# A change to a kernel

A Trainium2 kernel in raw Bass. Each change is traced through the code before it is run; then its result is given, and at the end why.

## The inputs

From the reference program:

~~~python
D_MODEL = 1024
BATCH = 1
SEQ = 512
DEPTH = 2
MEM_LEN = 256
N_MIXERS = 2
N_A = (DEPTH + N_MIXERS - 1) // N_MIXERS
N_B = DEPTH // N_MIXERS
ROPE_THETA = 10000.0
NORM_EPS = 1e-6
DA_HEADS = D_MODEL // 128
DA_QK_DIM = 64
DA_V_DIM = 2 * DA_QK_DIM
DA_Q_BLOCK = 128
DB_PAIRS = ((128, 1), (512, 4), (2048, 16))
DB_SLOTS = 8
DB_HEAD_DIM = 128
DB_Q_BLOCK = 64
XA_HEADS = 4
XA_HEAD_DIM = D_MODEL // XA_HEADS
D_FF = 4 * D_MODEL
kernel_name = 'hybrid_diff_dilated_encoder'
_drawn_inputs = setup_inputs
def setup_inputs(seed: int = 0) -> dict:
    key = jax.random.key(seed)
    ks = jax.random.split(key, 24)
    def gain(k, shape):
        return 1.0 + 0.05 * jax.random.normal(k, shape, jnp.float32)
    def weight(k, shape, fan_in):
        return jax.random.normal(k, shape, jnp.float32) * (fan_in ** -0.5)
    D = D_MODEL
    da_w = DA_HEADS * DA_V_DIM
    db_w = len(DB_PAIRS) * DB_SLOTS * DB_HEAD_DIM
    xa_w = XA_HEADS * XA_HEAD_DIM
    x = jax.random.normal(ks[0], (BATCH, SEQ, D), jnp.float32)
    mem = jax.random.normal(ks[1], (BATCH, MEM_LEN, D), jnp.float32)
    positions = (jnp.arange(SEQ, dtype=jnp.int32)[None, :]
                 + jax.random.randint(ks[2], (BATCH, 1), 0, 1024, dtype=jnp.int32))
    return {
        'x': x,
        'mem': mem,
        'positions': positions,
        'mix_pre_g': gain(ks[3], (DEPTH, D)),
        'mix_post_g': gain(ks[4], (DEPTH, D)),
        'da_w_qkv': weight(ks[5], (N_A, D, 3 * da_w), D),
        'da_lambda': 0.1 * jax.random.normal(ks[6], (N_A, 4, DA_QK_DIM), jnp.float32),
        'da_subln_g': gain(ks[7], (N_A, DA_V_DIM)),
        'da_w_o': weight(ks[8], (N_A, da_w, D), da_w),
        'db_w_qkv': weight(ks[9], (N_B, D, 3 * db_w), D),
        'db_w_o': weight(ks[10], (N_B, DB_SLOTS * DB_HEAD_DIM, D), DB_SLOTS * DB_HEAD_DIM),
        'xa_pre_g': gain(ks[11], (DEPTH, D)),
        'mem_g': gain(ks[12], (DEPTH, D)),
        'xa_wq': weight(ks[13], (DEPTH, D, xa_w), D),
        'xa_wkv': weight(ks[14], (DEPTH, D, 2 * xa_w), D),
        'xa_wo': weight(ks[15], (DEPTH, xa_w, D), xa_w),
        'xa_post_g': gain(ks[16], (DEPTH, D)),
        'ffn_pre_g': gain(ks[17], (DEPTH, D)),
        'w_up': weight(ks[18], (DEPTH, D, D_FF), D),
        'w_down': weight(ks[19], (DEPTH, D_FF, D), D_FF),
        'ffn_post_g': gain(ks[20], (DEPTH, D)),
    }
def setup_inputs(seed=0):
    import zlib
    import numpy as np
    out = dict(_drawn_inputs(seed))
    spreads = {}
    factors = {}
    for name, (base, spread) in spreads.items():
        noise = np.random.default_rng([zlib.crc32(name.encode()), seed]).standard_normal(out[name].shape)
        drawn = base * np.exp(spread * noise) if base else spread * noise
        out[name] = __import__('jax').numpy.asarray(drawn.astype(out[name].dtype))
    for name, factor in factors.items():
        out[name] = (out[name] * factor).astype(out[name].dtype)
    return out
~~~

## The kernel

This version passes the check below. Parts that the changes do not touch are left out, as marked.

~~~python
import math
from contextlib import ExitStack
import numpy as np
import concourse.bass as bass
from concourse import mybir
D = 1024
S = 512
MEM = 256
P = 128
KT = D // P
NB = 512
EPS = 1e-6
THETA = 10000.0
DA_HEADS, DA_DQ = 8, 64
LAMBDA_INIT = 0.8 - 0.6 * math.exp(-0.3 * 0)
GROUPS, DB_DH = 3, 128
HALF = 4
DIL = 4
RADIUS = 64
XA_HEADS, XA_DH = 4, 256
XB = XA_DH // P
FF = 4 * D
CHUNKS = FF // D
# ... lines 24 to 28 left out
    for at, dh in ((0, DA_DQ), (2, DB_DH)):
# ... lines 30 to 42 left out
def numbered(names, sizes):
    at, n = {}, 0
    for name, size in zip(names, sizes):
        at[name] = n
        n += size
    return at, n
UNITS, TOTAL_UNITS = numbered(
    ["qkv0", "o0", "kv0", "xq0", "xo0", "ff0", "qkv1a", "qkv1b", "o1", "kv1", "xq1", "xo1", "ff1"],
    [6, 2, 4, 2, 2, 4 * CHUNKS, 3 * GROUPS, 3 * GROUPS, 2, 4, 2, 2, 4 * CHUNKS])
SPLIT_NAMES = ["pre0", "o0", "mem0", "xpre0", "xo0", "fpre0", "ff0", "pre1", "o1", "mem1", "xpre1", "xo1",
               "fpre1", "ff1"]
SPLITS, _ = numbered(SPLIT_NAMES, [KT * CHUNKS if n.startswith("ff") else KT for n in SPLIT_NAMES])
STAGED_NAMES = [n for n in SPLIT_NAMES if n not in ("o0", "xo0", "o1", "xo1")]
STAGED, _ = numbered(STAGED_NAMES, [KT * CHUNKS if n.startswith("ff") else KT for n in STAGED_NAMES])
STAT_NAMES = ["pre0", "mem0", "mix0", "xpre0", "xa0", "fpre0", "ff0",
              "pre1", "mem1", "mix1", "xpre1", "xa1", "fpre1", "ff1"]
# ... lines 59 to 66 stand in the diff
    return before + (POOLED[name] - 1 if k is None else k)
def stat_bank(name):
    return 4 * (STAT_BEFORE[name] % 2) + 3
def banks_out(u, m, ii=0, nb=4):
    return ii * 4 + (4 * (u // 2) + (m + 1) * (4 // nb))
def residue(ap, r):
    return ap.rearrange("p (l r) -> p r l", r=DIL)[:, r]
def build(nc, x, mem, positions, gains, consts, lam, subln_g, da_w_qkv, da_w_o, db_w_qkv, db_w_o,
# ... lines 75 to 78 left out
    AX = mybir.AxisListType
    def tiles(w):
        return w.rearrange("(r a p) (n c) -> r n p a c", a=2, p=P, c=NB)
    with ExitStack() as ctx:
        def sb(name, shape, dt=f32, scope=ctx):
            return scope.enter_context(nc.sbuf_tensor(name, shape, dt))
        def sem(name):
            return ctx.enter_context(nc.semaphore(name))
        x_sb = sb("x_sb", [P, KT, S])
        y_sb = sb("y_sb", [P, KT, S])
        act_hi = sb("act_hi", [P, KT, S], f32r)
        act_lo = sb("act_lo", [P, KT, S], f32r)
# ... lines 91 to 93 left out
        cos_sb = sb("cos_sb", [P, 1, S])
        sin_sb = sb("sin_sb", [P, 1, S])
        posf = sb("posf", [P, S])
        mask = sb("mask", [P, DIL, S + 2 * P], bf16)
        stage = sb("stage", [P, 2, S])
        half = sb("half", [P, 2, S])
        rstd = sb("rstd", [P, S])
# ... lines 101 to 103 left out
        lam_w = sb("lam_w", [P, 8])
# ... lines 105 to 110 left out
        small = sb("small", [P, 2, 8])
# ... lines 112 to 129 left out
        with ExitStack() as scope:
            xq = sb("xq", [P, KT, S], scope=scope)
# ... lines 132 to 134 left out
            mem_hi = sb("mem_hi", [P, KT, MEM], f32r, scope=scope)
            mem_lo = sb("mem_lo", [P, KT, MEM], f32r, scope=scope)
# ... lines 137 to 140 left out
        ps = ctx.enter_context(nc.psum_tensor("ps", [P, 8, NB], f32))
# ... lines 142 to 146 left out
        bank_out = [sem("bank_out0"), sem("bank_out1")]
# ... lines 148 to 158 left out
        rope_done = sem("rope_done")
# ... lines 160 to 166 left out
        tables_scaled = sem("tables_scaled")
        x_loaded = [sem(f"x_loaded{j}") for j in range(KT // 2)]
# ... lines 169 to 208 left out
        att_d = Attention("diff", DA_HEADS, S // P)
        att_l = [Attention(f"dil{h}", HALF, S // P + 2, wide=True) for h in range(2)]
        att_x = [Attention(f"cross{i}", XA_HEADS, MEM // P, narrow=True) for i in range(2)]
# ... lines 212 to 216 left out
        def _(sp):
# ... lines 218 to 236 left out
            def after_attention(layer, att):
# ... lines 238 to 250 left out
                up, down = tiles(w_up[layer]), tiles(w_down[layer])
# ... lines 252 to 278 left out
        def _(pool):
# ... lines 280 to 320 left out
            for n in range(16):
                u = UNITS["qkv0"] + n // 4
                dst = (q0 if n < 8 else k0)[:, n % 8:n % 8 + 1, :]
# ... lines 324 to 359 left out
        def _(act):
            def heads_of(g, ii=0):
                act.wait_ge(raw_loaded[g % 4], ii * 32 + 16 * (g // 4 + 1))
                if g >= 2:
                    v, j = divmod(g - 2, 4)
                    if j < 3:
                        act.wait_ge(pair_used, ii * 6 + (3 * v + j + 1))
                    else:
                        act.wait_ge(bank_done, ii * 8 + 4 * (v + 1))
                nc.scalar.activation(w_hi[:, g % 2], raw[:, g % 4], ACT.Copy).then_inc(w_hi_ready, 1)
            def unit(u, bank=None, ii=0, nb=4, between=None):
                for m in range(4):
                    if m < 2:
                        heads_of(4 * u + 2 + m, ii)
                        if between:
                            between(m)
                for m in range(4):
                    if m % 2 == 0 and u + 1 < TOTAL_UNITS:
                        heads_of(4 * u + 4 + m // 2, ii)
                    if bank and m < nb:
                        bank(m)
                    if between and m % 2 == 1:
                        between(2 + m // 2)
            def copies(u, dst, nb=4, width=NB, scale=None, squares_at=None, between=None):
                def bank(m):
                    src = ps[:, 4 * (u % 2) + m, 0:width]
                    act.wait_ge(bank_done, 4 * u + (m + 1) * (4 // nb))
                    if squares_at is not None:
                        nc.scalar.activation(sq[:, squares_at + m, 0:width], src, ACT.Square).then_inc(sq_ready, 1)
                    nc.scalar.activation(dst(m), src, ACT.Copy, scale=scale(m) if scale else 1.0
                                         ).then_inc(bank_out[u % 2], 4 // nb)
                unit(u, bank, nb=nb, between=between)
            def root(name, width=S):
                n = STATS[name]
                act.wait_ge(stat_done, n + 1)
                nc.scalar.activation(rstd[:, 0:width], ps[:, stat_bank(name), 0:width], ACT.Ln,
                                     bias=eps[:, 0:1], scale=1.0 / D).then_inc(ln_done, 1)
                act.wait_ge(ln_done, n + 1)
                nc.scalar.activation(rstd[:, 0:width], rstd[:, 0:width], ACT.Exp,
                                     scale=-0.5).then_inc(rstd_ready, 1)
# ... lines 400 to 408 stand in the diff
            def post_norm(post):
                return lambda k: act.wait_ge(x_ready, KT * post + k + 1)
            def copy_columns(first_unit, n):
# ... lines 412 to 415 left out
            def sines(layer):
                act.wait_ge(angles, 2 * layer + 1)
                s = C_SIGN1 if layer else C_SIGN0
                nc.scalar.activation(sin_sb[:, 0, :], y_sb[:, 2, :], ACT.Sin, scale=cst[:, s:s + 1]).then_inc(tables, 1)
                act.wait_ge(angles, 2 * layer + 2)
                nc.scalar.activation(cos_sb[:, 0, :], y_sb[:, 3, :], ACT.Sin).then_inc(tables, 1)
                nc.scalar.preload_act_table_set("natural_log_exp_and_others")
            def attention(a, exp, *events):
                for t in range(a.n + max(e[0] for e in events) + 1):
                    if t < a.n:
                        act.wait_ge(a.taken, t + 1)
                        if t > a.lag:
                            act.wait_ge(a.turned, t - a.lag)
                        exp(a, t)
                    if a.lag <= t < a.n + a.lag:
                        n = t - a.lag
                        act.wait_ge(a.turned, n + 1)
                        if n >= 2:
                            act.wait_ge(a.weighed, n - 1)
                        nc.scalar.activation(a.p[:, n % 2, 0:a.blocks * P], a.turned_all(n),
                                             ACT.Copy).then_inc(a.pT, 1)
                    for after, event in events:
                        h, off = divmod(t - after, a.steps)
                        if off == 0 and 1 <= h <= a.heads:
                            event(a, h - 1)
# ... lines 441 to 456 stand in the diff
            def by_column(ap):
                return ap.rearrange("p (r l) -> p r l", r=DIL)
            def dilated_to_y(a, h):
# ... lines 460 to 466 left out
            def first_half_split(k):
                def event(a, h):
                    if h == 0:
                        act.wait_ge(att_l[0].o_out, k + 1)
                        nc.scalar.activation(act_hi[:, k, :], y_sb[:, k, :], ACT.Copy).then_inc(hi_ready, 1)
                return event
            def diff_out(a, h):
# ... lines 474 to 476 left out
                nc.scalar.activation(stage[:, h % 2, :], ps[:, 6 + h % 2, :], ACT.Square).then_inc(sub_sq, 1)
                nc.scalar.activation(y_sb[:, h, :], ps[:, 6 + h % 2, :], ACT.Copy).then_inc(a.o_out, 1)
            def diff_root(a, h):
# ... lines 480 to 482 left out
                nc.scalar.activation(half[:, h % 2, :], ps[:, 5, :], ACT.Ln, bias=eps[:, 0:1],
                                     scale=1.0 / P).then_inc(sub_ln, 1)
                act.wait_ge(sub_ln, h + 1)
                nc.scalar.activation(half[:, h % 2, :], half[:, h % 2, :], ACT.Exp,
                                     scale=-0.5).then_inc(sub_rstd, 1)
            def diff_head(a, h):
                act.wait_ge(sub_y, h + 1)
                nc.scalar.activation(act_hi[:, h, :], y_sb[:, h, :], ACT.Copy).then_inc(hi_ready, 1)
            def head_split(a, h):
                act.wait_ge(a.weighed, a.steps * (h + 1))
                for b in range(XB):
                    nc.scalar.activation(act_hi[:, XB * h + b, :], ps[:, 6 + b, :], ACT.Copy).then_inc(hi_ready, 1)
            nc.scalar.preload_act_table_set("natural_log_exp_and_others")
# ... lines 496 to 502 stand in the diff
                        sines(layer)
                    if j == 1 and layer == 0:
                        act.wait_ge(lam_sums, 2)
                        nc.scalar.activation(lam_w[:, 2:4], lam_w[:, 0:2], ACT.Exp).then_inc(lam_exp, 1)
# ... lines 507 to 513 left out
            for n in range(2):
                copies(u + 4 + n, lambda m, n=n: v0[:, m, n * NB:(n + 1) * NB],
                       scale=lambda m: rstd_cols[:, m:m + 1])
            attention(att_d, exp_diff, (2, diff_out), (5, diff_root), (7, diff_head))
            for layer in range(2):
                if layer == 1:
                    for h in range(2):
                        u = UNITS["qkv1a" if h == 0 else "qkv1b"]
                        unit(u, lambda m: root("pre1") if m == 0 and h == 0 else None,
                             between=tables_between(1) if h == 0 else None)
# ... lines 524 to 530 left out
                        for g in range(GROUPS):
                            copies(u + g, lambda m, g=g: v1[:, g, m, :],
                                   scale=lambda m, g=g: rstd_cols[:, m + (DIL if g else 0):][:, 0:1])
# ... lines 534 to 546 left out
                def mem_heads(j):
                    for k in (2 * j, 2 * j + 1):
                        staged_head(f"mem{layer}", k, mem_hi, MEM)
                copies(u, lambda m: y_sb[:, m, :], squares_at=0, between=mem_squares)
                copies(u + 1, lambda m: y_sb[:, 4 + m, :], squares_at=4, between=mem_heads)
                root(f"mix{layer}")
# ... lines 553 to 566 stand in the diff
                for n in range(2):
# ... lines 568 to 574 stand in the diff
                        n = 4 * up + m
                        act.wait_ge(bank_out[(u + up) % 2], banks_out(u + up, m, c * 2))
                        act.wait_ge(hi_ready, c * KT + (split + n - 1))
                        act.wait_ge(lo_ready, c * KT + (split + n - 1))
# ... lines 579 to 595 left out
                def y_squares(j):
                    for k in (2 * j, 2 * j + 1):
                        act.wait_ge(bank_out[(v + 2 + k // 4) % 2], banks_out(v + 2 + k // 4, k % 4))
                        nc.scalar.activation(sq[:, k, :], y_sb[:, k, :], ACT.Square).then_inc(sq_ready, 1)
                unit(v + 3, between=y_squares)
# ... lines 601 to 607 stand in the diff
            def step(ins):
                nonlocal steps
                steps += 1
                ins.then_inc(dve_step, 1)
                dve.wait_ge(dve_step, steps)
            def rests_of(g, ii=0):
                dve.wait_ge(w_hi_ready, ii * 8 + (g + 1))
                nc.vector.tensor_tensor(w_lo[:, g % 2], raw[:, g % 4], w_hi[:, g % 2].bitcast(f32),
                                        ALU.subtract).then_inc(w_lo_ready, 1)
            def unit(u, bank=None, ii=0, between=None, done=2, ahead=2):
                for j in range(2):
                    if 2 + j >= done:
                        rests_of(4 * u + 2 + j, ii)
                    if between:
                        between(j)
                for m in range(4):
                    if m % 2 == 0 and u + 1 < TOTAL_UNITS:
                        rests_of(4 * u + 4 + m // 2, ii)
                    if m == 3 and ahead == 3:
                        rests_of(4 * u + 6, ii)
                    if bank:
# ... lines 629 to 638 stand in the diff
                    if n0 + m >= 2:
                        dve.wait_ge(rope_done, ii * 8 + (n0 + m - 1))
                    for at in range(0, P, swap):
                        to = at ^ swap
                        last = nc.vector.tensor_tensor(half[to:to + swap, m % 2:m % 2 + 1, :],
                                                       src[at:at + swap], sin_sb[at:at + swap], ALU.mult)
                    last.then_inc(bank_out[u % 2], 1)
                unit(u, bank, ii, **kw)
            def rest(name, k, dst_lo, hi, source):
                dve.wait_ge(hi_ready, SPLITS[name] + k + 1)
# ... lines 649 to 654 left out
            def mem_tile(layer, i):
                name = f"mem{layer}"
                if i < KT:
                    stage_free(name, i)
                    nc.vector.scalar_tensor_tensor(stage[:, i % 2, 0:MEM], mem_sb[:, i, :], gcol(layer, "mem_g", i),
                                                   rstd[:, 0:MEM], ALU.mult, ALU.mult).then_inc(staged, 1)
# ... lines 661 to 690 stand in the diff
                step(nc.vector.tensor_scalar(angle, posf[:, :], cst[:, inv:inv + 1], None, ALU.mult))
                step(nc.vector.tensor_scalar(turns, angle, 1.0 / (2 * math.pi), None, ALU.mult))
                step(nc.vector.tensor_scalar(turns, turns, 12582912.0, None, ALU.add))
# ... lines 694 to 699 left out
                nc.vector.tensor_scalar(y_sb[:, 3, :], turns, -1.0, math.pi / 2, ALU.mult, ALU.add).then_inc(angles, 1)
            def attention(a, take, probs, *events):
                mids = 0
                def mid(ins):
                    nonlocal mids
                    mids += 1
                    ins.then_inc(a.mid, 1)
                    dve.wait_ge(a.mid, mids)
                for t in range(a.n + max([1] + [e[0] for e in events]) + 1):
                    if t < a.n:
                        dve.wait_ge(a.scores, t + 1)
                        take(a, t, mid)
                    if 1 <= t <= a.n:
                        probs(a, t - 1, mid)
                    for after, event in events:
# ... lines 715 to 737 stand in the diff
                e = a.e[:, t % (a.lag + 1), 0:a.blocks * P]
                nc.vector.tensor_scalar(e, e, small[:, t % 2, 6:7], None, ALU.mult).then_inc(a.probs, 1)
            def probs_diff(a, t, mid):
                s = small[:, t % 2]
# ... lines 742 to 754 stand in the diff
            for i in range(3, KT + 2):
                renew0(i)
            def angles_between(layer):
                def between(j):
                    if j != 0:
                        return
                    if layer == 0:
                        prepare()
                    reduced_angles(layer)
                return between
            def prepare():
# ... lines 766 to 772 left out
                for n in range(2):
                    nc.vector.tensor_reduce(lam_w[:, n:n + 1], lam_sb[:, 2 * n, :], AX.X, ALU.add).then_inc(lam_sums, 1)
                dve.wait_ge(constants, 4)
                step(nc.vector.tensor_reduce(phase4[:, :], ident[:, :].rearrange("p (a b) -> p b a", b=DIL), AX.X, ALU.add))
# ... lines 777 to 786 stand in the diff
            dve.wait_ge(lam_exp, 1)
            step(nc.vector.tensor_tensor(lam_w[:, 4:5], lam_w[:, 3:4], lam_w[:, 2:3], ALU.subtract))
            step(nc.vector.tensor_scalar(lam_w[:, 5:6], lam_w[:, 4:5], -LAMBDA_INIT, None, ALU.add))
            def diff_scale(h):
                dve.wait_ge(sub_rstd, h + 1)
                nc.vector.scalar_tensor_tensor(y_sb[:, h, :], y_sb[:, h, :], subg[:, 1:2], half[:, h % 2, :],
# ... lines 793 to 799 stand in the diff
                k = HALF + h
                rest("o1", k, by_token(act_lo[:, k, :]), by_token(act_hi[:, k, :]),
                     ps[:, 6 + h % 2, :].rearrange("p (r l) -> p r l", r=DIL))
# ... lines 803 to 807 left out
            for layer in range(2):
                if layer == 1:
                    for h in range(2):
                        u = UNITS["qkv1a" if h == 0 else "qkv1b"]
                        n0 = 16 + 8 * GROUPS * h
                        def rope(kind, g, ii, **kw):
# ... lines 814 to 820 stand in the diff
                            rope(1, bass.ds(g, 1), g)
                            rope(2, bass.ds(g + 1, 1), g)
                        rope(2 * GROUPS - 1, slice(GROUPS - 1, GROUPS), 0)
# ... lines 824 to 832 left out
                def mem_rests(j):
                    if j == 0:
                        dve.wait_ge(rstd_ready, STATS[f"mem{layer}"] + 1)
                        mem_tile(layer, 0)
                    for i in (2 * j + 1, 2 * j + 2):
                        mem_tile(layer, i)
                unit(u)
# ... lines 840 to 866 stand in the diff
                        n = 4 * up + m
                        dve.wait_ge(bank_done, c * 16 + (4 * (u + up) + m + 1))
                        dve.wait_ge(staged, c * KT + (first + n - 1))
                        nc.vector.scalar_tensor_tensor(half[:, n % 2, :], ps[:, 4 * ((u + up) % 2) + m, :], 0.0,
                                                       rstd[:, :], ALU.max, ALU.mult
                                                       ).then_inc(bank_out[(u + up) % 2], 1)
# ... lines 873 to 875 left out
                def square_rest(n, c):
                    dve.wait_ge(hi_ready, c * KT + (split + n + 1))
                    nc.vector.tensor_tensor(ff_lo[:, n, :], stage[:, n % 2, :], ff_hi[:, n, :].bitcast(f32),
                                            ALU.subtract).then_inc(lo_ready, 1)
                def share_of(down, c):
                    v = u + 2 + down
                    def bank(m):
                        tile = y_sb[:, 4 * down + m, :]
                        dve.wait_ge(bank_done, c * 16 + (4 * v + m + 1))
                        dve.wait_ge(bank_out[v % 2], banks_out(v - 2, m, c * 2))
                        nc.vector.tensor_tensor(tile, ps[:, 4 * (v % 2) + m, :], tile,
                                                ALU.add).then_inc(bank_out[v % 2], 1)
                    return bank
                def first_bank(m):
                    if m == 0:
                        dve.wait_ge(rstd_ready, STATS[f"fpre{layer}"] + 1)
# ... lines 892 to 901 left out
                unit(u + 4 * c + 1, relus_of(1, c))
                square_rest(KT - 1, c)
                unit(u + 4 * c + 2, share_of(0, c))
# ... lines 905 to 911 stand in the diff
            def unit(u, hi, lo, split, ii=0, split_ii=0, tokens=None, nb=4, width=NB, last_bank=None, before=None):
                s = 4 * (u % 2)
                if u >= 2:
                    pe.wait_ge(bank_out[u % 2], ii * 4 + 4 * (u // 2))
                for j in range(4):
                    if j == 3 and before:
                        before()
                    pe.wait_ge(w_lo_ready, ii * 8 + (4 * u + j + 1))
                    for a in range(2):
                        k = 2 * j + a
                        pe.wait_ge(lo_ready, split_ii * KT + (split + k + 1))
                        for m in range(nb):
                            if last_bank and k == 0 and m == 3:
                                last_bank()
                            wh, wl = w_hi[:, j % 2, a], w_lo[:, j % 2, a]
                            if tokens is None:
                                c = slice(m * P, (m + 1) * P)
                                passes = ((wl[:, c], hi[:, k]), (wh[:, c], lo[:, k]), (wh[:, c], hi[:, k]))
                            else:
                                th, tl = tokens(hi[:, k], m), tokens(lo[:, k], m)
                                passes = ((tl, wh), (th, wl), (th, wh))
                            for n, (left, right) in enumerate(passes):
                                last = nc.tensor.matmul(ps[:, s + m, 0:width], left, right,
                                                        start=(k == 0 and n == 0), stop=(k == KT - 1 and n == 2))
                            if k == KT - 1:
                                last.then_inc(bank_done, 4 // nb)
                    if j < 3:
                        last.then_inc(pair_used, 1)
            def natural(ap, m):
                return ap[:, m * P:(m + 1) * P]
            def statistic(name, part=None, squares=sq):
                v, width = STAT_BEFORE[name], squares.shape[-1]
                bank = ps[:, stat_bank(name), 0:width]
                if part != 1:
                    if v >= 2:
                        pe.wait_ge(bank_out[v % 2], 4 * (v // 2))
                    pe.wait_ge(sq_summed, summed(name))
                    last = nc.tensor.matmul(bank, ones[:, :], squares[:, 0, :], start=True, stop=(part is None))
                if part == 1:
                    for k in range(4, KT):
                        pe.wait_ge(sq_ready, KT * STATS[name] + k + 1)
                        last = nc.tensor.matmul(bank, ones[:, :], squares[:, k, :], start=False, stop=(k == KT - 1))
                if part != 0:
                    last.then_inc(stat_done, 1)
            def sums_read(name):
                return lambda: pe.wait_ge(ln_done, STATS[name] + 1)
# ... lines 958 to 966 left out
            def attention(a, scores, scores_read, per_step, weigh, o_free, head_stat=None):
                for t in range(a.n + a.lag + 3):
                    if t < a.n:
                        if t >= a.depth:
                            pe.wait_ge(scores_read, per_step * (t - a.depth + 1))
                        scores(t // a.steps, t % a.steps, t).then_inc(a.scores, 1)
                    if a.lag <= t < a.n + a.lag:
                        n = t - a.lag
                        pe.wait_ge(a.probs, n + 1)
                        copied = n if a.single else n - 1
                        if copied > 0:
                            pe.wait_ge(a.pT, copied)
                        for b in range(a.blocks):
                            last = nc.tensor.transpose(a.turn_banks(n, b),
                                                       a.e[:, n % (a.lag + 1), b * P:(b + 1) * P], ident[:, :])
                        last.then_inc(a.turned, 1)
                    if a.lag < t <= a.n + a.lag:
                        n = t - a.lag - 1
                        pe.wait_ge(a.pT, n + 1)
                        if n % a.steps == 0:
                            o_free(n // a.steps)
                        weigh(n // a.steps, n % a.steps, n).then_inc(a.weighed, 1)
                    h, off = divmod(t - 4, a.steps)
                    if head_stat and off == 0 and 1 <= h <= a.heads:
                        head_stat(h - 1)
# ... lines 992 to 995 left out
                return o_free
            def p_of(a, n, b):
                return a.p[:, n % 2, b * P:(b + 1) * P]
# ... lines 999 to 1006 stand in the diff
                unit(u + 4 + n, act_hi, act_lo, SPLITS["pre0"], tokens=natural, last_bank=read if n == 0 else None)
            pe.wait_ge(rope_done, 16)
            for n in range(2):
                pe.wait_ge(bank_out[(u + 4 + n) % 2], banks_out(u + 4 + n, 3))
# ... lines 1011 to 1027 left out
            attention(att_d, scores_diff, att_d.exps, 2, weigh_diff, o_read(att_d), head_stat)
            pe.wait_ge(att_d.o_out, DA_HEADS)
            for layer in range(2):
                if layer == 1:
# ... lines 1032 to 1039 stand in the diff
                        unit(u + 2 * GROUPS - 1, act_hi, act_lo, split)
                        read = columns(u + 2 * GROUPS, 2) if h == 0 else None
                        for g in range(GROUPS):
                            unit(u + 2 * GROUPS + g, act_hi, act_lo, split, tokens=natural if g == 0 else residue,
                                 last_bank=read if g == 0 else None)
                        pe.wait_ge(rope_done, 16 + 8 * GROUPS * (h + 1))
                        for g in range(GROUPS):
                            v = u + 2 * GROUPS + g
                            pe.wait_ge(bank_out[v % 2], banks_out(v, 3))
# ... lines 1049 to 1066 left out
                        else:
                            def o_split(head):
                                if head >= 2:
                                    pe.wait_ge(lo_ready, SPLITS["o1"] + HALF + head - 1)
                            attention(att_l[h], scores_dilated, att_l[h].taken, 1, weigh_dilated, o_split)
                o = UNITS[f"o{layer}"]
                split = SPLITS[f"o{layer}"]
# ... lines 1074 to 1077 left out
                statistic(f"mix{layer}", 1)
                u = UNITS[f"kv{layer}"]
                split = SPLITS[f"mem{layer}"]
# ... lines 1081 to 1091 stand in the diff
                def scores_cross(h, s, t):
                    v, m = divmod(XB * h + XB - 1, 4)
                    pe.wait_ge(bank_out[(u + v) % 2], banks_out(u + v, m))
# ... lines 1095 to 1105 left out
                def split_read(h):
                    if h >= 1:
                        pe.wait_ge(lo_ready, SPLITS[f"xo{layer}"] + XB * h)
# ... lines 1109 to 1111 left out
                unit(u, act_hi, act_lo, SPLITS[f"xo{layer}"])
                unit(u + 1, act_hi, act_lo, SPLITS[f"xo{layer}"], before=lambda: statistic(f"xa{layer}", 0))
                statistic(f"xa{layer}", 1)
# ... lines 1115 to 1121 stand in the diff
                    unit(u + 3, *down, c * 2, split_ii=c)
                    unit(u + 4, *up, c * 2)
                c = CHUNKS - 1
# ... lines 1125 to 1158 left out
~~~

## The check

Each version is built for the chip and then run in the instruction-level simulator with its race detector on. The run must end, and the outputs must be finite and agree with the reference within bounds. A version can fail by a data race, a semaphore race, a deadlock, NaN or inf, wrong values, a read of memory that it has not written, or a refusal by the build. The simulator fills memory that was never written with NaN and refuses most reads of bytes that still belong to an earlier tile.

## Change 1, to the kernel above

~~~diff
--- before.py
+++ after.py
@@ -59,8 +59,10 @@
 STATS, _ = numbered(STAT_NAMES, [1] * len(STAT_NAMES))
 STAT_BEFORE = {"pre0": UNITS["qkv0"] + 1, "ff0": UNITS["qkv1a"], "pre1": UNITS["qkv1a"] + 1, "ff1": TOTAL_UNITS}
 for _l in "01":
-    STAT_BEFORE.update({"mem" + _l: UNITS["o" + _l] + 1, "mix" + _l: UNITS["kv" + _l], "xpre" + _l: UNITS["xq" + _l],
+    STAT_BEFORE.update({"mem" + _l: UNITS["o" + _l] + 1, "mix" + _l: UNITS["kv" + _l], "xpre" + _l: UNITS["xq" + _l] + 1,
                         "xa" + _l: UNITS["ff" + _l], "fpre" + _l: UNITS["ff" + _l] + 1})
+PLAN = [(0, None), (1, None), (2, None), (None, 0), (3, None), (None, 1), (4, None), (None, 2), (5, None),
+        (None, 3), (6, None), (None, 4), (7, None), (None, 5), (None, 6), (None, 7), (None, 8)]
 POOLED = {n: 4 if n[:2] in ("mi", "xa", "ff") else KT for n in STAT_NAMES}
 def summed(name, k=None):
     before = sum(POOLED[n] - 1 for n in STAT_NAMES[:STATS[name]])
@@ -400,9 +402,8 @@
             def staged_head(name, k, dst, width=S):
                 act.wait_ge(staged, STAGED[name] + k + 1)
                 nc.scalar.activation(dst[:, k, :], stage[:, k % 2, 0:width], ACT.Copy).then_inc(hi_ready, 1)
-            def renew(name, i, x_new, slack=1):
-                if slack <= i < KT + slack:
-                    k = i - slack
+            def renew(name, k, x_new):
+                if k is not None and 0 <= k < KT:
                     x_new(k)
                     nc.scalar.activation(sq[:, k, :], x_sb[:, k, :], ACT.Square).then_inc(sq_ready, 1)
                     staged_head(name, k, act_hi)
@@ -441,16 +442,16 @@
             def exp_diff(a, t):
                 for c in range(2):
                     nc.scalar.activation(a.e[:, t % (a.lag + 1), c * S:(c + 1) * S], ps[:, a.score_bank(t) + c, :], ACT.Exp,
-                                         bias=small[:, t % 2, 2 + c:3 + c], scale=DA_DQ ** -0.5,
+                                         bias=small[:, t % 2, 2 + c:3 + c],
                                          accum_out=small[:, t % 2, 4 + c:5 + c]).then_inc(a.exps, 1)
             def exp_cross(a, t):
                 nc.scalar.activation(a.e[:, t % (a.lag + 1), 0:MEM], ps[:, a.score_bank(t), 0:MEM], ACT.Exp,
-                                     bias=small[:, t % 2, 2:3], scale=XA_DH ** -0.5,
+                                     bias=small[:, t % 2, 2:3],
                                      accum_out=small[:, t % 2, 4:5]).then_inc(a.exps, 1)
             def exp_dilated(a, t):
                 w = a.blocks * P
                 nc.scalar.activation(a.e[:, t % 3, 0:w], a.e[:, t % 3, 0:w], ACT.Exp,
-                                     bias=small[:, t % 2, 2:3],
+                                     bias=small[:, t % 2, 2:3], scale=-1.0,
                                      accum_out=small[:, t % 2, 4:5]).then_inc(a.exps, 1)
             def by_token(ap):
                 return ap.rearrange("p (l r) -> p r l", r=DIL)
@@ -496,7 +497,7 @@
             heads_of(0)
             heads_of(1)
             for i in range(KT + 2):
-                renew("pre0", i, lambda k: act.wait_ge(x_loaded[k // 2], 16))
+                renew("pre0", i - 1, lambda k: act.wait_ge(x_loaded[k // 2], 16))
             def tables_between(layer):
                 def between(j):
                     if j == 1:
@@ -553,14 +554,13 @@
                 u = UNITS[f"kv{layer}"]
                 for n in range(4):
                     def between(j, n=n):
-                        renew(f"xpre{layer}", 4 * n + j, post_norm(3 * layer), 2)
+                        renew(f"xpre{layer}", PLAN[4 * n + j][1], post_norm(3 * layer))
                     if n < 2:
                         copies(u + n, lambda m, n=n: xv[:, m, n * NB:(n + 1) * NB], nb=2, between=between)
                     else:
                         copies(u + n, lambda m, n=n: xk[:, 4 * (n - 2) + m, :], width=MEM, between=between)
                 u = UNITS[f"xq{layer}"]
-                root(f"xpre{layer}")
-                unit(u)
+                unit(u, lambda m: root(f"xpre{layer}") if m == 0 else None)
                 unit(u + 1)
                 attention(att_x[layer], exp_cross, (3, head_split))
                 u = UNITS[f"xo{layer}"]
@@ -568,7 +568,7 @@
                     copies(u + n, lambda m, n=n: y_sb[:, 4 * n + m, :], squares_at=4 * n)
                 root(f"xa{layer}")
                 for i in range(KT + 2):
-                    renew(f"fpre{layer}", i, post_norm(3 * layer + 1))
+                    renew(f"fpre{layer}", i - 1, post_norm(3 * layer + 1))
                 u, first, split = UNITS[f"ff{layer}"], STAGED[f"ff{layer}"], SPLITS[f"ff{layer}"]
                 def squares_of(up, c):
                     def bank(m):
@@ -601,7 +601,7 @@
                 root(f"ff{layer}")
                 if layer == 0:
                     for i in range(KT + 2):
-                        renew("pre1", i, post_norm(2))
+                        renew("pre1", i - 1, post_norm(2))
         @block.vector
         def _(dve):
             steps = 0
@@ -629,10 +629,10 @@
                         bank(m)
                     if between and m % 2 == 1:
                         between(2 + m // 2)
-            def rope_banks(u, dst, n0, swap, ii=0, layer=None, **kw):
+            def rope_banks(u, dst, n0, swap, ii=0, scaling=None, **kw):
                 def bank(m):
-                    if layer is not None and m == 0:
-                        scale_tables(layer)
+                    if m == 0 and scaling:
+                        scaling()
                     src = ps[:, 4 * (u % 2) + m:4 * (u % 2) + m + 1, :]
                     dve.wait_ge(bank_done, ii * 8 + (4 * u + m + 1))
                     nc.vector.tensor_tensor(dst(m), src, cos_sb[:, :, :], ALU.mult)
@@ -661,30 +661,40 @@
                 if i >= 1:
                     dve.wait_ge(staged, STAGED[name] + i)
                     rest(name, i - 1, mem_lo[:, i - 1, :], mem_hi[:, i - 1, :], stage[:, (i - 1) % 2, 0:MEM])
-            def renew(name, layer, gains_name, i, x_new, post_norm=None, slack=1):
-                if i < KT and post_norm:
+            def renew(name, layer, gains_name, i, s, x_new, post_norm=None):
+                if i is not None and i < KT and post_norm:
                     g_layer, g_name = post_norm
                     nc.vector.scalar_tensor_tensor(y_sb[:, i, :], y_sb[:, i, :], gcol(g_layer, g_name, i),
                                                    rstd[:, :], ALU.mult, ALU.mult).then_inc(y_scaled, 1)
-                if name and slack <= i < KT + slack:
-                    k = i - slack
+                if name and s is not None and 0 <= s < KT:
+                    k = s
                     x_new(k)
                     stage_free(name, k)
                     nc.vector.tensor_scalar(stage[:, k % 2, :], x_sb[:, k, :], gcol(layer, gains_name, k), None,
                                             ALU.mult).then_inc(staged, 1)
-                if name and slack < i <= KT + slack:
-                    k = i - slack - 1
+                if name and s is not None and s >= 1:
+                    k = s - 1
                     dve.wait_ge(staged, STAGED[name] + k + 1)
                     rest(name, k, act_lo[:, k, :], act_hi[:, k, :], stage[:, k % 2, :])
             def x_added(post):
                 return lambda k: dve.wait_ge(x_ready, KT * post + k + 1)
-            def scale_tables(layer):
+            scalings = 0
+            def scale_tables(layer, factor):
+                nonlocal scalings
                 dve.wait_ge(rstd_ready, STATS[f"pre{layer}"] + 1)
                 dve.wait_ge(tables, 2 * layer + 2)
                 for table in (cos_sb, sin_sb):
-                    nc.vector.tensor_tensor(table[:, 0, :], table[:, 0, :], rstd[:, :],
+                    nc.vector.scalar_tensor_tensor(table[:, 0, :], table[:, 0, :], factor, rstd[:, :],
+                                                   ALU.mult, ALU.mult).then_inc(tables_scaled, 1)
+                scalings += 2
+                dve.wait_ge(tables_scaled, scalings)
+            def unscale_tables(factor):
+                nonlocal scalings
+                for table in (cos_sb, sin_sb):
+                    nc.vector.tensor_scalar(table[:, 0, :], table[:, 0, :], factor, None,
                                             ALU.mult).then_inc(tables_scaled, 1)
-                dve.wait_ge(tables_scaled, 2 * layer + 2)
+                scalings += 2
+                dve.wait_ge(tables_scaled, scalings)
             def reduced_angles(layer):
                 inv = C_INV1 if layer else C_INV0
                 angle, turns, r = y_sb[:, 0, :], y_sb[:, 1, :], y_sb[:, 2, :]
@@ -715,23 +725,20 @@
                         h, off = divmod(t - after, a.steps)
                         if off == 0 and 1 <= h <= a.heads:
                             event(h - 1)
-            def take_max(width, count, scale):
+            def take_max(width, count):
                 def take(a, t, mid):
                     b = a.score_bank(t)
-                    mid(nc.vector.tensor_reduce(small[:, t % 2, 0:count], ps[:, b:b + count, 0:width], AX.X, ALU.max))
-                    nc.vector.tensor_scalar(small[:, t % 2, 2:2 + count], small[:, t % 2, 0:count], -scale, None,
-                                            ALU.mult).then_inc(a.taken, 1)
+                    nc.vector.tensor_reduce(small[:, t % 2, 2:2 + count], ps[:, b:b + count, 0:width], AX.X, ALU.max,
+                                            negate=True).then_inc(a.taken, 1)
                 return take
             def take_masked(a, t, mid):
                 if t >= 3:
                     dve.wait_ge(a.turned, t - 2)
                 w, b = a.blocks * P, a.score_bank(t)
-                mid(nc.vector.tensor_tensor_reduce(
+                nc.vector.tensor_tensor_reduce(
                     out=a.e[:, t % 3, 0:w], in0=ps[:, b:b + 2, :].rearrange("p b c -> p (b c)")[:, 0:w],
-                    in1=mask[:, t % DIL, :], scale=DB_DH ** -0.5, scalar=-3.0e38, op0=ALU.add, op1=ALU.max,
-                    accum_out=small[:, t % 2, 0:1]))
-                nc.vector.tensor_scalar(small[:, t % 2, 2:3], small[:, t % 2, 0:1], -1.0, None,
-                                        ALU.mult).then_inc(a.taken, 1)
+                    in1=mask[:, t % DIL, :], scale=-DB_DH ** -0.5, scalar=3.0e38, op0=ALU.add, op1=ALU.min,
+                    accum_out=small[:, t % 2, 2:3]).then_inc(a.taken, 1)
             def probs_plain(a, t, mid):
                 dve.wait_ge(a.exps, t + 1)
                 mid(nc.vector.reciprocal(small[:, t % 2, 6:7], small[:, t % 2, 4:5]))
@@ -742,13 +749,12 @@
                 e = a.e[:, t % 3]
                 dve.wait_ge(a.exps, 2 * t + 2)
                 mid(nc.vector.reciprocal(s[:, 6:8], s[:, 4:6]))
-                mid(nc.vector.tensor_scalar(s[:, 7:8], s[:, 7:8], lam_w[:, 5:6], None, ALU.mult))
-                mid(nc.vector.tensor_scalar(e[:, S:2 * S], e[:, S:2 * S], s[:, 7:8], None, ALU.mult))
+                mid(nc.vector.tensor_scalar(e[:, S:2 * S], e[:, S:2 * S], s[:, 7:8], lam_w[:, 5:6], ALU.mult, ALU.mult))
                 nc.vector.scalar_tensor_tensor(e[:, 0:S], e[:, 0:S], s[:, 6:7], e[:, S:2 * S], ALU.mult,
                                                ALU.add).then_inc(a.probs, 1)
             dve.wait_ge(gain_loaded, 16)
             rests_of(0)
-            renew0 = lambda i: renew("pre0", 0, "mix_pre_g", i, lambda k: dve.wait_ge(x_loaded[k // 2], 16))
+            renew0 = lambda i: renew("pre0", 0, "mix_pre_g", i, i - 1, lambda k: dve.wait_ge(x_loaded[k // 2], 16))
             for i in range(3):
                 renew0(i)
             rests_of(1)
@@ -777,10 +783,11 @@
                 nc.vector.tensor_scalar(phase4[:, :], phase4[:, :], -MASKED, MASKED, ALU.mult,
                                         ALU.add).then_inc(phase_ready, 1)
             u = UNITS["qkv0"]
+            scalings_at = {0: lambda: scale_tables(0, DA_DQ ** -0.5), 2: lambda: unscale_tables(DA_DQ ** 0.5)}
             for n in range(4):
                 dst = q0 if n < 2 else k0
                 rope_banks(u + n, lambda m, dst=dst, n=n: dst[:, 4 * (n % 2) + m:4 * (n % 2) + m + 1, :],
-                           4 * n, DA_DQ // 2, layer=0 if n == 0 else None, done=3 if n else 2, ahead=3,
+                           4 * n, DA_DQ // 2, scaling=scalings_at.get(n), done=3 if n else 2, ahead=3,
                            between=angles_between(0) if n == 0 else None)
             unit(u + 4, done=3)
             unit(u + 5)
@@ -793,7 +800,7 @@
                                                ALU.mult, ALU.mult).then_inc(sub_y, 1)
             def diff_rest(h):
                 rest("o0", h, act_lo[:, h, :], act_hi[:, h, :], y_sb[:, h, :])
-            attention(att_d, take_max(S, 2, DA_DQ ** -0.5), probs_diff, (6, diff_scale), (8, diff_rest))
+            attention(att_d, take_max(S, 2), probs_diff, (6, diff_scale), (8, diff_rest))
             def by_token(ap):
                 return ap.rearrange("p (l r) -> p r l", r=DIL)
             def dilated_rest(h):
@@ -814,7 +821,7 @@
                             rope_banks(u + kind, lambda m: (k1 if kind % 2 else q1)[:, g, m, :],
                                        n0 + 4 * kind, DB_DH // 2, ii, **kw)
                         if h == 0:
-                            rope(0, slice(0, 1), 0, layer=1, between=angles_between(1))
+                            rope(0, slice(0, 1), 0, scaling=lambda: scale_tables(1, 1.0), between=angles_between(1))
                         else:
                             rope(0, slice(0, 1), 0)
                         with dve.Fori(0, GROUPS - 1) as g:
@@ -840,27 +847,30 @@
                 unit(u + 1, between=mem_rests)
                 u = UNITS[f"kv{layer}"]
                 dve.wait_ge(rstd_ready, STATS[f"mix{layer}"] + 1)
+                def planned(at):
+                    renew(f"xpre{layer}", layer, "xa_pre_g", *PLAN[at], x_added(3 * layer), (layer, "mix_post_g"))
                 for n in range(4):
-                    unit(u + n, between=lambda j, n=n: renew(
-                        f"xpre{layer}", layer, "xa_pre_g", 4 * n + j, x_added(3 * layer), (layer, "mix_post_g"), 2))
+                    unit(u + n, between=lambda j, n=n: planned(4 * n + j))
+                planned(16)
                 u = UNITS[f"xq{layer}"]
                 for n in range(2):
                     def queries(m, n=n):
                         if n == 0 and m == 0:
                             dve.wait_ge(rstd_ready, STATS[f"xpre{layer}"] + 1)
                         dve.wait_ge(bank_done, 4 * (u + n) + m + 1)
-                        nc.vector.tensor_tensor(xq[:, 4 * n + m, :], ps[:, 4 * ((u + n) % 2) + m, :], rstd[:, :],
-                                                ALU.mult).then_inc(bank_out[(u + n) % 2], 1)
+                        nc.vector.scalar_tensor_tensor(xq[:, 4 * n + m, :], ps[:, 4 * ((u + n) % 2) + m, :],
+                                                       XA_DH ** -0.5, rstd[:, :], ALU.mult, ALU.mult
+                                                       ).then_inc(bank_out[(u + n) % 2], 1)
                     unit(u + n, queries)
                 def head_rests(h):
                     for k in range(XB * h, XB * (h + 1)):
                         rest(f"xo{layer}", k, act_lo[:, k, :], act_hi[:, k, :], ps[:, 6 + k % XB, :])
-                attention(att_x[layer], take_max(MEM, 1, XA_DH ** -0.5), probs_plain, (3, head_rests))
+                attention(att_x[layer], take_max(MEM, 1), probs_plain, (3, head_rests))
                 for n in range(2):
                     unit(UNITS[f"xo{layer}"] + n)
                 dve.wait_ge(rstd_ready, STATS[f"xa{layer}"] + 1)
                 for i in range(KT + 2):
-                    renew(f"fpre{layer}", layer, "ffn_pre_g", i, x_added(3 * layer + 1), (layer, "xa_post_g"))
+                    renew(f"fpre{layer}", layer, "ffn_pre_g", i, i - 1, x_added(3 * layer + 1), (layer, "xa_post_g"))
                 u, first, split = UNITS[f"ff{layer}"], STAGED[f"ff{layer}"], SPLITS[f"ff{layer}"]
                 def relus_of(up, c, index=0):
                     def bank(m):
@@ -905,7 +915,7 @@
                 unit(u + 4 * c + 3, share_of(1, c))
                 dve.wait_ge(rstd_ready, STATS[f"ff{layer}"] + 1)
                 for i in range(KT + 2):
-                    renew("pre1" if layer == 0 else None, 1, "mix_pre_g", i, x_added(3 * layer + 2),
+                    renew("pre1" if layer == 0 else None, 1, "mix_pre_g", i, i - 1, x_added(3 * layer + 2),
                           (layer, "ffn_post_g"))
         @block.tensor
         def _(pe):
@@ -999,8 +1009,9 @@
             pe.wait_ge(constants, 4)
             u = UNITS["qkv0"]
             for n in range(4):
-                unit(u + n, act_hi, act_lo, SPLITS["pre0"], before=(lambda: statistic("pre0")) if n == 0 else None,
-                     last_bank=sums_read("pre0") if n == 1 else None)
+                if n == 1:
+                    statistic("pre0")
+                unit(u + n, act_hi, act_lo, SPLITS["pre0"], last_bank=sums_read("pre0") if n == 1 else None)
             pe.wait_ge(rstd_ready, STATS["pre0"] + 1)
             read = columns(u + 4, 1)
             for n in range(2):
@@ -1032,8 +1043,9 @@
                     split = SPLITS["pre1"]
                     for h in range(2):
                         u = UNITS["qkv1a" if h == 0 else "qkv1b"]
-                        unit(u, act_hi, act_lo, split, last_bank=sums_read("ff0") if h == 0 else None,
-                             before=(lambda: statistic("pre1")) if h == 0 else None)
+                        unit(u, act_hi, act_lo, split, last_bank=sums_read("ff0") if h == 0 else None)
+                        if h == 0:
+                            statistic("pre1")
                         with pe.Fori(0, GROUPS - 1) as g:
                             unit(u + 1, act_hi, act_lo, split, g, last_bank=sums_read("pre1"))
                             unit(u + 2, act_hi, act_lo, split, g)
@@ -1081,11 +1093,10 @@
                 for n in range(2):
                     unit(u + n, mem_hi, mem_lo, split, tokens=natural, nb=2)
                 for n in range(2, 4):
-                    unit(u + n, mem_hi, mem_lo, split, width=MEM, last_bank=sums_read(f"mix{layer}"),
-                         before=(lambda: statistic(f"xpre{layer}")) if n == 3 else None)
+                    unit(u + n, mem_hi, mem_lo, split, width=MEM, last_bank=sums_read(f"mix{layer}"))
                 u = UNITS[f"xq{layer}"]
-                unit(u, act_hi, act_lo, SPLITS[f"xpre{layer}"], last_bank=sums_read(f"xpre{layer}"))
-                unit(u + 1, act_hi, act_lo, SPLITS[f"xpre{layer}"])
+                unit(u, act_hi, act_lo, SPLITS[f"xpre{layer}"], before=lambda: statistic(f"xpre{layer}"))
+                unit(u + 1, act_hi, act_lo, SPLITS[f"xpre{layer}"], last_bank=sums_read(f"xpre{layer}"))
                 for n in range(4):
                     v = UNITS[f"kv{layer}"] + n
                     pe.wait_ge(bank_out[v % 2], banks_out(v, 3))
@@ -1115,7 +1126,8 @@
                 u = UNITS[f"ff{layer}"]
                 up = (act_hi, act_lo, SPLITS[f"fpre{layer}"])
                 down = (ff_hi, ff_lo, SPLITS[f"ff{layer}"])
-                unit(u, *up, last_bank=sums_read(f"xa{layer}"), before=lambda: statistic(f"fpre{layer}"))
+                unit(u, *up, last_bank=sums_read(f"xa{layer}"))
+                statistic(f"fpre{layer}")
                 with pe.Fori(0, CHUNKS - 1) as c:
                     unit(u + 1, *up, c * 2, last_bank=sums_read(f"fpre{layer}"))
                     unit(u + 2, *down, c * 2, split_ii=c)
~~~

### Trace

1. The hunks, in order.
- `STAT_BEFORE["xpre"]` becomes `UNITS["xq"]+1`; `PLAN` is added. Moves the PSUM bank of the xpre statistic.
- ScalarE `renew` takes `k` directly: `sq`, `stage`, `act_hi`.
- `exp_diff` and `exp_cross` lose `scale`; `exp_dilated` gains `scale=-1.0`.
- pre0, fpre and pre1 calls pass `i - 1`; xpre uses `PLAN[..][1]`; `root("xpre")` moves into bank 0 of unit xq.
- VectorE `rope_banks` takes `scaling`; `renew` takes `i, s`; `scale_tables` gains `factor`; `unscale_tables` is new: `cos_sb`, `sin_sb`, `tables_scaled`.
- `take_max` uses `negate=True` into `small[..., 2:]`; `take_masked` uses min into `small[..., 2:3]`; `probs_diff` fuses two multiplies.
- `planned`, and `queries` with `XA_DH ** -0.5`: `xq`, `y_sb`, `rstd`.
- TensorE: statistics pre0, pre1 and fpre move after their unit; xpre moves into `before` of unit xq, and its `last_bank` to xq+1.

2. Numbers. UNITS: qkv0 0, o0 6, kv0 8, xq0 12, xo0 14, ff0 16, qkv1a 32, qkv1b 41, o1 50, kv1 52, xq1 56. STATS: pre0 0, mem0 1, mix0 2, xpre0 3. Unit u writes banks `4*(u%2)` to `4*(u%2)+nb-1`, with `nb=2` in the first two kv units and `nb=4` elsewhere.

3. Bank of xpre. Before: v=12, bank 3. Now v=13 (57 in layer 1), bank 7.
- The statistic issues at j=3 of unit 12, which writes banks 0-3, so there is no overlap.
- Bank 7 was last written by unit 11. The wait is `bank_out[1] >= 4*(13//2) = 24`, the sum over units 1, 3, 5, 7, 9, 11, so ScalarE's `copies` of unit 11 are complete.
- Unit 13 writes bank 7 at k=0, m=3, after `sums_read`: `ln_done >= 4`.
- Layer 1: `4*28 = 112` counts the 28 odd units 1 to 55.
- Unit 12's own bank 3 last held mix0 (v=8). It was released by `sums_read("mix")` in unit 10. Both banks are guarded.

4. Can the moved `root("xpre")` deadlock?
- ScalarE `unit(12)` issues `heads_of(50)`, `(51)`, `(52)`, then the root, which waits `stat_done >= 4`.
- `heads_of(52)`: `divmod(50,4) = (12,2)`, so it waits `pair_used >= 39`. TensorE gives that after j=2 of unit 12, before `before()`.
- The statistic needs `sq_summed`, which follows the squares of `renew`, all issued earlier in the kv units. The GpSimd lines that produce `sq_summed` are left out.
- VectorE `unit(12)` issues `rests_of(50)`, `(51)`, `(52)`, then `queries(0)` waits `rstd_ready >= 4`. TensorE j=3 needs `w_lo_ready >= 52`, given by `rests_of(51)`.
- `heads_of(53)` follows the root and waits `bank_done >= 52`. Of the weight pairs, unit 13's j=0 needs only g=52. No cycle forms.

5. PLAN across engines, with `at = 4n+j`.
- VectorE scales `y_sb` tiles 0-7 at at=0, 1, 2, 4, 6, 8, 10, 12, and stages k=0..7 at at=3, 5, 7, 9, 11, 13, 14, 15.
- Tile k is scaled before it is staged: 0 at 0 then 3; 3 at 4 then 9; 7 at 12 then 15.
- ScalarE handles the same k at the same `at`, waiting `x_ready` and `staged`. VectorE reaches slot j=0,1 after `rests_of(4u+2+j)`, j=2 after `rests_of(4u+4)`, and j=3 after `rests_of(4u+5)`. ScalarE issues the matching `heads_of` before its own `between` of that slot.
- `rest` for k=s-1 waits `hi_ready`, produced at an earlier ScalarE slot. `planned(16)` has s=8: no staging, and `rest` for k=7.
- s=0 at at=3 stages only. The counts of `staged`, `hi_ready`, `lo_ready` and `y_scaled` stay at 8 each.

6. Does `root("xpre0")` overwrite `rstd` while VectorE still reads mix0's values? The last read is tile 7's scale at at=12, which increments `y_scaled`. ScalarE's `renew` for k=7 waits `x_ready >= 8` before the root in its queue. `x_ready` comes from GpSimd lines that are left out. On the printed side, VectorE's `staged` increment for k=7 also follows that read and is awaited by `staged_head`, which orders the write.

7. The `i - 1` calls. For i=0, s=-1 fails both tests. For i=8, s=7 stages. For i=9, s=8 fails `s < KT` and rests k=7. The old `slack=1` ranges give identical instructions. With `name=None` only the scale runs.

8. Statistics moved later.
- pre0: v=1, bank 7, after unit 0. ScalarE needs `bank_done >= 4` for `heads_of(5)` and VectorE's rope waits `rstd_ready`. Unit 0 finishes without either, since it needs only g=0..3.
- pre1: v=33, waits `bank_out[1] >= 64`, which covers units up to 31.
- fpre0: v=17, waits `>= 32`, which covers unit 15.
- Each following odd unit keeps `sums_read`. Only timing changes.

9. `unscale_tables` writes `cos_sb` and `sin_sb` in place at unit 2, m=0. Who read them before? The printed readers since `scale_tables` are VectorE's rope multiplies of units 0 and 1.
- Between the last one (bank 3 of unit 1) and the write come `between(3)` (None here), then `unit(2)` with `done=3`, which issues `rests_of(11)` and `rests_of(12)`.
- `rests_of(11)` waits `w_hi_ready >= 12`. `heads_of(11)` waits `pair_used >= 8`, from TensorE j=1 of unit 2.
- Unit 2 waits only `bank_out[0] >= 4`, which covers unit 0's rope reads, not unit 1's.
- `rests_of(12)` chains to `pair_used >= 9`, also unit 2. No semaphore chain passes through `bank_out[1] >= 4`.
- Unit 1's table reads and the write are therefore ordered only by the VectorE queue. The Trainium skill, "PSUM — Partial Sum Buffer", states that this queue is strict FIFO. The Trainium skill, "VectorE: DVE Perf Modes", says the next op does not start until the pipe empties, and warns that this does not make read-after-write safe.
- This pair is write-after-read with two intervening VectorE ops, so the reads precede the write. The read-after-write side is closed by `dve.wait_ge(tables_scaled, scalings)`, with values 2, 4, then 6 in layer 1.
- The GpSimd rope lines are left out.
- Layer 1's `sines` rewrites both tables behind `angles`, as before.

10. Values.
- q is scaled by 0.125 and k is restored by 8; both are powers of two, so exact. `xq` takes 1/16, also exact.
- `take_max` writes -max of scaled scores, and exp uses scale 1, matching the old result.
- Dilated: e = -scale·(s+mask), and its min is -max. `exp(-e + min)` equals `exp(scale·(s+mask) - max)`. The seed 3.0e38 suits min.
- `probs_diff` multiplies by 1/sum and then by -lambda. Both pointer scalars are fp32, which meets the one-dtype rule.

11. Dropped `mid` and `small` reuse.
- `small[:, t%2, 2:]` was read by exp(t-2). VectorE's `probs(t-2)` waited `exps` one trip earlier, before take(t).
- ScalarE's read waits `a.taken`, now attached to the producing instruction.
- For `take_masked`, that instruction has an accumulator output, which is a main op plus an accumulator read. The old `mid` hung its increment on the same call for the same purpose, and `then_inc` attaches to what the call returns.
- `mids` is a local count and stays consistent.
- On `negate=True`, the Trainium skill does not say.

12. Weighing. No certain fault appears. Banks, counts and algebra close. The riskiest new access is the in-place `unscale_tables` write after unit 1's reads. It rests on VectorE queue order before the write and on `dve.wait_ge(tables_scaled, scalings)` after it. A detector that demands a semaphore for same-engine write-after-read would report a data race there. The second risk is a build refusal of `negate`. The forecast is a pass.

Verdict before the run: it passes the check (chance of passing: 66 in 100).

### Result

The version failed with a data race.

~~~text
RaceCondition: Single-core race (core 0)
WRITE(sin_sb) without proper synchronization with prior op READ(sin_sb) which is DVE instruction #85, but this WRITE is only synchronized with DVE instructions through #83.
Prior Instruction I-4150 : DVE TensorTensor wait:S[rope_done]>=6 out=[dt.float32@half_set+33280:[[1024, 32], [1, 512]]] in=[dt.float32@ps_set+3584:[[4096, 32], [1, 512]], dt.float32@sin_sb_set:[[512, 32], [1, 512]]] op=AluOpType.mult 
Current Instruction I-4159 : DVE TensorScalarPtr out=[dt.float32@sin_sb_set:[[512, 128], [1, 512]]] in=[dt.float32@sin_sb_set:[[512, 128], [1, 512]], 8] op0=AluOpType.mult reverse0=False op1=AluOpType.bypass reverse1=False apply_transpose=False is_tensor_scalar_addr=False is_scalar_tensor_tensor=False is_tensor_tensor_scan=False negate_second_output=False  update:S[tables_scaled]++1
~~~

## Trying a fix

Step 9 found this unordered pair. `READ(sin_sb)`, DVE #85, waits `rope_done>=6`: unit 1, bank 3's first sine multiply. The write is `unscale_tables`' second, factor 8; synchronization ends at #83. Repair: wait there for unit 1's four increments, `bank_out[1] >= 4`, covering both tables.

~~~diff
--- before.py
+++ after.py
@@ -691,4 +691,6 @@
             def unscale_tables(factor):
                 nonlocal scalings
+                last_scaled = UNITS["qkv0"] + 1
+                dve.wait_ge(bank_out[last_scaled % 2], banks_out(last_scaled, 3))
                 for table in (cos_sb, sin_sb):
                     nc.vector.tensor_scalar(table[:, 0, :], table[:, 0, :], factor, None,
~~~

The fourth increment of `bank_out[1]` comes from the last sine multiply of unit 1, after every read of both tables, so the wait orders both writes. Unit 3's increments follow the wait and unit 5's follow those, so no uncounted one races. The awaited multiply is already issued, so no cycle forms. The remaining risk is a later fault that this one hid, such as the new `root` place or `negate`. Chance of passing: 83 in 100.

The patched version passed the check.

The passing run bears out that the missing semaphore wait was the fault, and that `negate` and the moved `root("xpre")` hid no second failure in the check; the patched version was not run on a chip. The patch cures the fault at the last reader's increment. It keeps every line of the change.

## Why change 1 failed

An awaited semaphore orders an in-place write after earlier VectorE reads for the check; queue order does not, as the message shows. In the kernel before the change, nothing rewrote the two tables between units 1 and 2, so the rope's reads needed no such wait. The same-engine hazard that the Trainium skill, "VectorE: DVE Perf Modes", reports as measured is read-after-write, not write-after-read, so harm on a chip is unsettled.

The trace in hindsight. Step 9 found the pair, then closed it in a way that the check does not accept: "This pair is write-after-read with two intervening VectorE ops, so the reads precede the write." It took queue order and intervening ops in place of a semaphore. Step 12 named the race as a risk and still forecast a pass. The kernel shows the detector's rule, though with read-after-write waits: `step`, `mid` and `dve.wait_ge(tables_scaled, scalings)` make VectorE wait on its own increments. Step 9's "Unit 2 waits only `bank_out[0] >= 4`" left out `w_lo_ready`: `rests_of(12)` awaits `heads_of(12)`, which awaits j=2 of TensorE's unit 2, which awaits `rests_of(10)`. That chain covers unit 1's reads up to m=2, so only bank 3's reads were ordered by the queue alone. Step 3's "Unit 12's own bank 3 last held mix0 (v=8)" is false: unit 10, with `nb=4`, writes bank 3 after mix0. Unit 12 is still guarded, because its wait `bank_out[0] >= 24` counts ScalarE's copies of unit 10.

To carry over. When a change adds a VectorE write to a buffer that earlier VectorE ops read, find a semaphore that the last reader, or a VectorE op after it, increments and that the writer awaits, directly or through a chain of waits; the race detector does not accept queue order or intervening ops in its place.
